# A change to a kernel

A Trainium2 kernel in raw Bass. Each change is traced through the code before it is run; then its result is given, and at the end why.

## The inputs

From the reference program:

~~~python
D_MODEL = 1024
BATCH = 1
SEQ = 256
DEPTH = 2
CTX_LEN = 256
GRID_W = 64
W_A = D_MODEL // 4
A_GROUPS = 4
A_CHUNK = 128
W_B = D_MODEL // 4
CONV_W = 3
HEAD_DIM = 64
W_C = D_MODEL // 2
N_HEADS = W_C // HEAD_DIM
N_KV = 2
WINDOW = 128
BLOCK = 128
MIX_WIDTH = W_A + W_B + W_C
ROPE_BASE = 10000.0
QUARTER = HEAD_DIM // 4
ATTN_SCALE = HEAD_DIM ** -0.5
EPS = 1e-6
SPLITS = (W_A, 2 * W_A, 2 * W_A + W_B, 2 * W_A + 2 * W_B, 2 * W_A + 3 * W_B,
          2 * W_A + 3 * W_B + W_C, 2 * W_A + 3 * W_B + W_C + N_KV * HEAD_DIM)
KV_START = 2 * W_A + 3 * W_B + W_C
IN_COLS = KV_START + 2 * N_KV * HEAD_DIM
N_EXPERTS = 16
N_GROUPS = 4
EXPERTS_PER_GROUP = N_EXPERTS // N_GROUPS
TOP_K = 2
D_EXPERT = 512
kernel_name = "hybrid_parallel_mixer_diffusion_trunk"
_drawn_inputs = setup_inputs
def setup_inputs(seed: int = 0) -> dict:
    key = jax.random.key(seed)
    ks = jax.random.split(key, 24)
    f32 = jnp.float32
    def nrm(k, shape, s):
        return jax.random.normal(k, shape, f32) * s
    return {
        "x": nrm(ks[0], (BATCH, SEQ, D_MODEL), 1.0),
        "c": nrm(ks[1], (BATCH, D_MODEL), 1.0),
        "ctx": nrm(ks[2], (BATCH, CTX_LEN, D_MODEL), 1.0),
        "c_ctx": nrm(ks[3], (D_MODEL,), 1.0),
        "w_mod": nrm(ks[4], (DEPTH, D_MODEL, 6 * D_MODEL), 0.5 * D_MODEL ** -0.5),
        "b_mod": nrm(ks[5], (DEPTH, 6 * D_MODEL), 0.02),
        "norm1_g": 1.0 + nrm(ks[6], (DEPTH, D_MODEL), 0.02),
        "norm2_g": 1.0 + nrm(ks[7], (DEPTH, D_MODEL), 0.02),
        "w_in": nrm(ks[8], (DEPTH, D_MODEL, IN_COLS), D_MODEL ** -0.5),
        "gmlp_g": 1.0 + nrm(ks[9], (DEPTH, W_A), 0.02),
        "w_s": nrm(ks[10], (DEPTH, A_GROUPS, A_CHUNK, A_CHUNK), A_CHUNK ** -0.5),
        "b_s": nrm(ks[11], (DEPTH, A_GROUPS, A_CHUNK), 0.02),
        "conv_w": nrm(ks[12], (DEPTH, CONV_W, W_B), CONV_W ** -0.5),
        "attn_sink": nrm(ks[13], (DEPTH, N_HEADS), 0.5),
        "w_out": nrm(ks[14], (DEPTH, MIX_WIDTH, D_MODEL), MIX_WIDTH ** -0.5),
        "router_w": nrm(ks[15], (D_MODEL, N_EXPERTS), D_MODEL ** -0.5),
        "router_b": nrm(ks[16], (N_EXPERTS,), 0.01),
        "w_gate": nrm(ks[17], (DEPTH, N_EXPERTS, D_MODEL, D_EXPERT), D_MODEL ** -0.5),
        "w_up": nrm(ks[18], (DEPTH, N_EXPERTS, D_MODEL, D_EXPERT), D_MODEL ** -0.5),
        "w_down": nrm(ks[19], (DEPTH, N_EXPERTS, D_EXPERT, D_MODEL), D_EXPERT ** -0.5),
        "final_g": 1.0 + nrm(ks[20], (D_MODEL,), 0.02),
    }
def setup_inputs(seed=0):
    import zlib
    import numpy as np
    out = dict(_drawn_inputs(seed))
    spreads = {}
    factors = {'gmlp_g': 6.049, 'b_s': 8.0, 'attn_sink': 21.756, 'final_g': 8.779}
    for name, (base, spread) in spreads.items():
        noise = np.random.default_rng([zlib.crc32(name.encode()), seed]).standard_normal(out[name].shape)
        drawn = base * np.exp(spread * noise) if base else spread * noise
        out[name] = __import__('jax').numpy.asarray(drawn.astype(out[name].dtype))
    for name, factor in factors.items():
        out[name] = (out[name] * factor).astype(out[name].dtype)
    return out
~~~

## The kernel

This version passes the check below. Parts that the changes do not touch are left out, as marked.

~~~python
from contextlib import ExitStack
import numpy as np
import concourse.bass as bass
from concourse import mybir
F32 = mybir.dt.float32
I32 = mybir.dt.int32
U32 = mybir.dt.uint32
ALU = mybir.AluOpType
ACT = mybir.ActivationFunctionType
AX = mybir.AxisListType.X
P = 128
MB = 1 << 20
EPS = 1e-6
GRID_W = 64
ROPE_BASE = 10000.0
SLOTS = 64
RING = 3
MASKED = -1e30
C_ID, C_COS, C_SIN, C_MASK, C_FOLD, C_COUNT = 0, 128, 256, 384, 640, 656
N_CONST = 664
R_BEFORE, R_ONES, R_PREFIX = 0, 128, 256
def shape_constants(head_dim):
# ... lines 23 to 30 left out
    consts = np.concatenate([
        np.eye(P), cos2[0], cos2[1], sin2[0], sin2[1],
        np.where(j > i, MASKED, 0.0), np.where(i > j, MASKED, 0.0),
        (i % 32 == np.arange(16)), np.tile(np.arange(8), (P, 1)),
    ], axis=1).astype(np.float32)
    return consts
def router_constants(n_experts):
    i, j = np.arange(P)[:, None], np.arange(P)[None, :]
    before = (np.arange(n_experts)[None, :] < np.arange(n_experts + 1)[:, None]).reshape(1, -1)
    return np.concatenate([i < j, np.ones((P, P)), np.tile(before, (P, 1))], axis=1).astype(np.float32)
class Stage:
    def __init__(self, sem, total):
        self.sem, self.total = sem, total
    def at(self, layer, n):
        return layer * self.total + n
class Window:
    def __init__(self, eng, limit):
        self.eng, self.limit, self.flying = eng, limit, []
    def room(self, nbytes):
        while self.flying and sum(n for n, _, _ in self.flying) + nbytes > self.limit:
            _, sem, value = self.flying.pop(0)
            self.eng.wait_ge(sem, value)
    def started(self, nbytes, sem, value):
        self.flying.append((nbytes, sem, value))
class Tally:
    def __init__(self, eng, sem):
        self.eng, self.sem, self.n = eng, sem, 0
    def inc(self, ins):
        ins.then_inc(self.sem, 1)
        self.n += 1
        return self.n
    def link(self, ins):
        self.eng.wait_ge(self.sem, self.inc(ins))
def hybrid_trunk(nc, x, c, ctx, c_ctx, w_mod, b_mod, norm1_g, norm2_g, w_in, gmlp_g, w_s, b_s,
                 conv_w, attn_sink, w_out, router_w, router_b, w_gate, w_up, w_down, final_g,
                 consts, rconsts, out):
    DEPTH, D, _ = w_mod.shape
    KD = D // P
    W_A = gmlp_g.shape[1]
    A_GROUPS = w_s.shape[1]
    NH = attn_sink.shape[1]
    HD = 64
    NKV = 2
    W_C = NH * HD
    W_B = conv_w.shape[2]
    COL_U, COL_V, COL_B, COL_C, COL_Z = 0, W_A, 2 * W_A, 2 * W_A + W_B, 2 * W_A + 2 * W_B
    COL_Q = 2 * W_A + 3 * W_B
    COL_K = COL_Q + W_C
    IN_COLS = w_in.shape[2]
    KV2 = IN_COLS - COL_K
    SCALE = HD ** -0.5
    NE = w_gate.shape[1]
    FE = w_gate.shape[3]
    KF = FE // P
    NX, NALL = 2, 4
    MODW = 6 * D
    NTILE = 2 * NALL * P // SLOTS + NE
    NP = 6 * DEPTH
    HK = KD // 2
    MQ = D // 4
    FIRST = 4
    NT = [NALL if l < DEPTH - 1 else NX for l in range(DEPTH)]
    es = ExitStack()
    with es:
        def sb(name, shape, dt=F32):
            return es.enter_context(nc.sbuf_tensor(name, shape, dt))
        def sem(name):
            return es.enter_context(nc.semaphore(name))
        def lsem(name):
            return [sem(f"{name}_{l}") for l in range(DEPTH)]
        mod_d = nc.dram_tensor("mod_rows", [DEPTH, 2, MODW], F32).ap()
        hsort = nc.dram_tensor("h_by_expert", [NTILE * SLOTS, D], F32).ap()
        ysort = nc.dram_tensor("y_by_expert", [NTILE * SLOTS, D], F32).ap()
        SLOT = 2 * KD * FE + KF * D
        big = sb("weight_ring", [P, RING * SLOT])
        xres = sb("residual", [P, NALL, D])
        ybuf = sb("conv_y", [P, D])
# ... lines 108 to 135 left out
        def slot(n, a=0, m=SLOT):
            return big[:, (n % RING) * SLOT + a:(n % RING) * SLOT + a + m]
        def wgate(n):
            return slot(n, 0, KD * FE).rearrange("p (k f) -> p k f", k=KD)
        def wup(n):
            return slot(n, KD * FE, KD * FE).rearrange("p (k f) -> p k f", k=KD)
        def wdown(n):
            return slot(n, 2 * KD * FE, KF * D).rearrange("p (k f) -> p k f", k=KF)
        def win(l, kind):
            off, n = KD * win_at[kind], cols_of[kind][1]
            return big[:, l * SLOT + off:l * SLOT + off + KD * n].rearrange("p (k f) -> p k f", k=KD)
        def wout(l):
            a = l * SLOT + KD * IN_COLS
            return big[:, a:a + KD * D].rearrange("p (k f) -> p k f", k=KD)
        def work(l, a, m):
            return slot(l + 2, a, m)
        def ht(l):
            return work(l, 0, 4096).rearrange("p (k t) -> p k t", k=KD)
        def mixt(l):
            return work(l, 4096, KD * NT[l] * P).rearrange("p (k t) -> p k t", k=KD)
        def scale2(l, s):
            return work(l, 2048 * s if NT[l] == NALL else 6144, 1024)
        def shift2(l, s):
            return work(l, (2048 * s if NT[l] == NALL else 6144) + 1024, 1024)
        def cz(l):
            return work(l, 8192, 1024).rearrange("p (j t) -> p j t", j=2)
        def ropet(l):
            return work(l, 9216, 768)
        sct = work(0, 9984, 256).rearrange("p (k m) -> p k m", k=KD)
        def hr(l, i):
            return work(l, 10240 + 1024 * i, 1024)
        def prob(l, i):
            return work(l, 10240 + 512 * i, 512)
        def probt(l, i):
            return work(l, 11264 + 512 * i, 512).rearrange("p (k q) -> p k q", k=4)
        def wmodbuf(m):
            a = {2: 2 * SLOT + 4096, 3: KD * win_at["b"]}.get(m, KD * IN_COLS + (m % 2) * HK * D)
            return big[:, a:a + HK * D].rearrange("p (k n) -> p k n", k=HK)
        def ybuf2(t, k):
            a = 4096 + 1024 * (2 * (t % 3) + k)
            return big[:, a:a + 1024]
        rt0 = 8192
        def chosen_experts(l):
            return work(l, rt0 + 896, (NALL + 1) * NE)
        def logit_quarters(l):
            return work(l, 9744, P)
        QW = W_C + 256
# ... lines 183 to 198 left out
        pb = [es.enter_context(nc.psum_tensor(f"bank{i}", [P, 512], F32)) for i in range(8)]
# ... lines 200 to 222 left out
        GROUPS = ['q', 'kv', 'v', 'c', 'z', 'b', 'u']
        s_win = {g: Stage(sem(f's_win_{g}'), 16) for g in GROUPS}
        s_wout = Stage(sem("s_wout"), 16)
        s_pj = Stage(sem("s_proj"), 20)
# ... lines 227 to 265 left out
        s_pre = Stage(sem("s_prefix"), 1)
        s_slot = Stage(sem("s_slot_numbers"), 1)
        s_pos = Stage(sem("s_pos"), 1)
        s_hz = sem('s_hsort_zero')
        s_scat = Stage(sem("s_scatter"), 128)
        GATE = (0, 2)
        s_we = [[sem(f"s_expert_{r}_{i}") for i in range(6)] for r in range(RING)]
        def weights_at(l, r, use):
            return (l * len(range(r, NE, RING)) + use) * 16
        s_hrow = lsem('s_hrow')
        s_hTp = lsem('s_hTp')
        s_hT = lsem('s_hT')
        s_gu = lsem('s_gateup')
        s_si = lsem('s_silu')
        s_a = lsem('s_a')
        s_at = lsem('s_aTp')
        s_aT = lsem('s_aT')
        s_d = lsem('s_down')
        s_y = lsem('s_y')
        s_yd = lsem('s_ystored')
        s_g2 = Stage(sem("s_g2"), 32)
        s_yg = [Stage(sem(f"s_ygather_{i}"), 64 if i == 0 else 32) for i in range(3)]
        s_yl = Stage(sem("s_ylow_scaled"), 4)
        s_comb = Stage(sem("s_combined"), 4)
        s_fg = sem('s_final_g')
        s_ssf = sem('s_ss_final')
        s_fin = sem('s_final')
        s_out = sem('s_out')
        s_r1, s_r2, s_vs, s_rv = (Stage(sem(n), 4) for n in ("s_root1", "s_root2", "s_vsum", "s_rootv"))
        s_rf = sem("s_root_final")
        s_yz = sem("s_ysort_rest")
        s_pl = sem("s_pool_chain")
        s_passed, s_pool_passed = sem("s_passed"), sem("s_pool_passed")
        s_dv = sem("s_dve_chain")
        s_ac = sem('s_act_chain')
        def proj_jobs(l):
            if l == 0:
                jobs = [("q", t, "A") for t in range(NT[l])] + [("kv", t, "V") for t in range(NALL)]
            else:
                jobs = [job for t in range(NALL) for job in ([("q", t, "A")] if t < NT[l] else []) + [("kv", t, "V")]]
            jobs += [("v", t, "A") for t in range(NT[l])]
            jobs += [("c", j, "A") for j in range(2)] + [("z", j, "V") for j in range(2)]
            jobs += [("b", j, "A") for j in range(2)] + [("u", j, "A") for j in range(2)]
            return jobs
        win_at = {"q": 0, "kv": W_C, "v": W_C + KV2, "c": W_C + KV2 + W_A, "z": W_C + KV2 + W_A + W_B,
                  "b": W_C + KV2 + W_A + 2 * W_B, "u": W_C + KV2 + W_A + 3 * W_B}
        MOD_JOBS = {0: 4, 1: 5, 2: 6, 3: 7, 5: 8, 7: 9, 9: 10, 11: 11, 12: 12, 13: 13, 14: 14, 15: 15,
                    16: 16, 17: 17, 18: 18, 19: 19}
        MOD_STEPS = {3: 20, 7: 21, 11: 22, 15: 23}
        def mod_bank(piece):
            return pb[piece if piece < 2 else 4 + piece % 2 if piece < 10 else 3]
        def turned(piece):
            return piece % 6 < 2
        def n_turned(upto):
            return sum(turned(n) for n in range(upto))
        def n_stored(upto):
            return sum(not turned(n) for n in range(upto))
        def evacuated(jobs, upto, eng):
            return sum(1 for j in jobs[:upto] if j[2] == eng)
        cols_of = {"q": (COL_Q, W_C), "kv": (COL_K, KV2), "v": (COL_V, W_A), "c": (COL_C, W_B),
                   "z": (COL_Z, W_B), "b": (COL_B, W_B), "u": (COL_U, W_A)}
        def steps(l):
            return [(t, h) for t in range(NT[l]) for h in range(NH)]
        def score_bank(i):
            return pb[(4, 5, 2)[i % 3]]
        def keys(t):
            return (0, 512) if t < NX else (256, 256)
        def pt_engine(i):
            return "A" if i % 2 == 0 else "V"
        def pt_count(i, eng):
            return i // 2 + 1 if eng == "A" else (i + 1) // 2
        MT_BIAS, MT_N1, MT_CONV = 0, 2 * KD, 3 * KD
        N_ROWS = 3 * KD + 6
        def mod_part(l, s, n):
            return mod_d[l, s, n * D:(n + 1) * D].partition_broadcast(P)
        block = es.enter_context(nc.Block())
        @block.sync
        def _(sp):
            def load_mod(m):
                l, n, kh = m // 12, m // 2 % 6, m % 2
                if m >= FIRST:
                    sp.wait_ge(s_modpe, m - 1 if m > FIRST + 1 else FIRST)
                window.room(2 * MB)
                window.started(2 * MB, s_wm[m % 4], 16 * (m // 4 + 1))
                sp.dma_start(wmodbuf(m), w_mod[l, kh * HK * P:(kh + 1) * HK * P, n * D:(n + 1) * D]
                             .rearrange("(k p) n -> p k n", p=P)).then_inc(s_wm[m % 4], 16)
            def load_win(l, g):
                c0, n = cols_of[g]
                window.room(n * 4 * D)
                window.started(n * 4 * D, s_win[g].sem, s_win[g].at(l, 16))
                sp.dma_start(win(l, g), w_in[l, :, c0:c0 + n].rearrange("(k p) n -> p k n", p=P)).then_inc(s_win[g].sem, 16)
            def load_wout(l):
                window.room(4 * MB)
                window.started(4 * MB, s_wout.sem, s_wout.at(l, 16))
                sp.dma_start(wout(l), w_out[l].rearrange("(k p) n -> p k n", p=P)).then_inc(s_wout.sem, 16)
            def load_small(l):
                sp.dma_start(ws_raw, w_s[l].rearrange("h p q -> p h q")).then_inc(s_small.sem, 16)
                for h in range(A_GROUPS):
                    r = 64 * (h % 2)
                    sp.dma_start(bsb[r:r + 64, h // 2, :], b_s[l, h].partition_broadcast(64)).then_inc(s_small.sem, 16)
                sp.dma_start(gvb[:, :], gmlp_g[l].partition_broadcast(P)).then_inc(s_small.sem, 16)
                sp.dma_start(sinkb[:, :], attn_sink[l].partition_broadcast(P)).then_inc(s_small.sem, 16)
                sp.dma_start(rows[0:MT_N1, :], b_mod[l, 0:2 * D].rearrange("(r p) -> r p", p=P)).then_inc(s_row.sem, 16)
                sp.dma_start(rows[MT_N1:MT_CONV, :], norm1_g[l].rearrange("(k p) -> k p", p=P)).then_inc(s_row.sem, 16)
                sp.dma_start(rows[MT_CONV:N_ROWS, :], conv_w[l].rearrange("w (j p) -> (w j) p", p=P)).then_inc(s_row.sem, 16)
            window = Window(sp, 4 * MB)
            def expert_parts(l, e, n):
                gate, up, down = (w_gate, wgate(n), KD), (w_up, wup(n), KD), (w_down, wdown(n), KF)
                for (w, d, k), hf in ((gate, 0), (up, 0), (gate, 1), (up, 1), (down, 0), (down, 1)):
                    rows_ = slice(hf * k // 2 * P, (hf + 1) * k // 2 * P)
                    src = (w[l, e, rows_, :].rearrange("(k p) n -> p k n", p=P) if isinstance(e, int)
                           else w[l, bass.ds(e, 1), rows_, :].rearrange("a (k p) n -> p (a k) n", p=P))
                    yield d[:, hf * k // 2:(hf + 1) * k // 2, :], src
            def load_expert(l, e, n, parts=range(6)):
                r = n % RING
                for i, (dst, src) in enumerate(expert_parts(l, e, n)):
                    if i not in parts:
                        continue
                    window.room(MB)
                    sp.dma_start(dst, src).then_inc(s_we[r][i], 16)
                    window.started(MB, s_we[r][i], weights_at(l, r, e // RING + 1))
            def load_expert_looped(l, e, n, use, first):
                r, q = n % RING, (n - 1) % RING
                before = use if n > l else use - 1
                for i, (dst, src) in enumerate(expert_parts(l, e, n)):
                    if i == 0:
                        sp.wait_ge(s_gu[l], first * 2)
                    elif i == 4:
                        sp.wait_ge(s_d[l], first)
                    if i < 3:
                        sp.wait_ge(s_we[q][i + 3], before * 16 + weights_at(l, q, 0))
                    else:
                        sp.wait_ge(s_we[r][i - 3], use * 16 + weights_at(l, r, 0))
                    sp.dma_start(dst, src).then_inc(s_we[r][i], 16)
            crow = work(0, 9216, 128)
            sp.dma_start(crow[0:KD, :], c.rearrange("a (k p) -> (a k) p", p=P)).then_inc(s_cvec, 16)
            sp.dma_start(crow[KD:2 * KD, :], c_ctx.rearrange("(k p) -> k p", p=P)).then_inc(s_cvec, 16)
            sp.dma_start(cst[:, :], consts).then_inc(s_const, 16)
            sp.dma_start(xres[:, 0:NX, :], x.rearrange("a (t p) d -> p (a t) d", p=P)).then_inc(s_x[0], 16)
            sp.dma_start(xres[:, NX:NALL, :], ctx.rearrange("a (t p) d -> p (a t) d", p=P)).then_inc(s_x[1], 16)
            load_mod(0)
            load_mod(1)
            load_small(0)
            load_mod(2)
            load_mod(3)
            load_win(0, "q")
            for l in range(DEPTH):
                for s in range(2):
                    sp.dma_start(mod_d[l, s, :], b_mod[l, :]).then_inc(s_binit, 16)
            load_win(0, "kv")
            sp.dma_start(rwb[:, :, :], router_w.rearrange("(k p) n -> p k n", p=P)).then_inc(s_rw, 16)
            sp.dma_start(rbb[:, :], router_b.partition_broadcast(P)).then_inc(s_rw, 16)
            m = FIRST
            for g in GROUPS[2:]:
                load_win(0, g)
                for _ in range(3):
                    load_mod(m)
                    m += 1
            load_mod(m)
            for l in range(DEPTH):
                sp.wait_ge(s_pj.sem, s_pj.at(l, 2 * NT[l] + NALL + 4))
                load_expert(l, 0, l)
                if l == 0:
                    for m in range(20, 24):
                        load_mod(m)
                    sp.wait_ge(s_modpe, 24)
                    load_wout(0)
                sp.wait_ge(s_pj.sem, s_pj.at(l, len(proj_jobs(l))))
                sp.wait_ge(s_conv.sem, s_conv.at(l, 2))
                sp.wait_ge(s_modw, 32 * n_stored(6 * l + 5))
                for s in range(NT[l] // 2):
                    dst = cz(l).rearrange("p j t -> p (j t)") if s == 0 else ybuf[:, :]
                    sp.dma_start(dst, mod_part(l, s, 2)).then_inc(s_g1.sem, 16)
                for s in range(NT[l] // 2):
                    sp.dma_start(scale2(l, s), mod_part(l, s, 4)).then_inc(s_a2.sem, 16)
                    sp.dma_start(shift2(l, s), mod_part(l, s, 3)).then_inc(s_a2.sem, 16)
                sp.wait_ge(s_gp.sem, s_gp.at(l, 2))
                sp.dma_start(vbuf[:, :], norm2_g[l].partition_broadcast(P)).then_inc(s_a2.sem, 16)
                sp.wait_ge(s_qtp.sem, s_qtp.at(l, NALL))
                sp.dma_start(work(l, 9216, 528), rconsts).then_inc(s_rc.sem, 16)
                load_expert(l, 1, l + 1, GATE)
                early = GATE if NT[l] < NALL else ()
                if early:
                    sp.wait_ge(s_gm.sem, s_gm.at(l, 4))
                    load_expert(l, 2, l + 2, early)
                sp.wait_ge(s_op.sem, s_op.at(l, 2 * NT[l]))
                load_expert(l, 1, l + 1, [i for i in range(6) if i not in GATE])
                sp.wait_ge(s_h2.sem, s_h2.at(l, NT[l]))
                sp.wait_ge(s_modw, 32 * n_stored(6 * l + 6))
                for s in range(NT[l] // 2):
                    sp.dma_start(vbuf[:, :] if s == 0 else ybuf[:, :], mod_part(l, s, 5)).then_inc(s_g2.sem, 16)
                sp.wait_ge(s_pos.sem, s_pos.at(l, 1))
                sp.wait_ge(s_hrow[l], 16)
                load_expert(l, 2, l + 2, [i for i in range(6) if i not in early])
                if l + 1 < DEPTH:
                    load_small(l + 1)
                with sp.Fori(0, (NE - 1) // RING - 1) as i:
                    for j in range(RING):
                        first = sp.value_load(tab[l][0:1, bass.ds(i * RING + (j + 1), 1)], min_val=0, max_val=NTILE)
                        load_expert_looped(l, i * RING + (RING + j), l + j, i + 2, first)
                window.flying = []
                first = sp.value_load(tab[l][0:1, NE - 3:NE - 2], min_val=0, max_val=NTILE)
                sp.wait_ge(s_d[l], first)
                load_expert(l, NE - 1, NE - 1 + l)
                if l + 1 < DEPTH:
                    first = sp.value_load(tab[l][0:1, NE - 2:NE - 1], min_val=0, max_val=NTILE)
                    sp.wait_ge(s_d[l], first)
                    for g in GROUPS[:5]:
                        load_win(l + 1, g)
                    sp.wait_ge(s_comb.sem, s_comb.at(l, NT[l]))
                    for g in GROUPS[5:]:
                        load_win(l + 1, g)
                    load_wout(l + 1)
                else:
                    sp.wait_ge(s_scat.sem, s_scat.at(l, 32 * NT[l]))
                    sp.dma_start(qtbuf[:, 0:D], final_g.partition_broadcast(P)).then_inc(s_fg, 16)
            for t in range(NX):
                sp.wait_ge(s_fin, t + 1)
                sp.dma_start(out[0, t * P:(t + 1) * P, :], hr(DEPTH - 1, t)).then_inc(s_out, 16)
            sp.wait_ge(s_out, 16 * NX)
        @block.gpsimd
        def _(pool):
            nc.gpsimd.memset(work(0, 9984, 256), 0.0).then_inc(s_sctz, 1)
            def store_mod(pieces):
                for n in pieces:
                    if turned(n):
                        continue
                    pool.wait_ge(s_mr, n + 1)
                    for s in range(2):
                        pool.dma_start(mod_d[n // 6, s, (n % 6) * D:(n % 6 + 1) * D].rearrange("(j n) -> j n", j=4),
                                       mrow[s:P:32, :], accum_op=ALU.add).then_inc(s_modw, 16)
            pl = Tally(pool, s_pl)
            def inv_root(dst, src, n):
                pl.link(nc.gpsimd.tensor_scalar(dst, src, 1.0 / n, EPS, ALU.mult, ALU.add))
                return nc.gpsimd.tensor_tensor(dst, dst, half, ALU.pow)
            half = st[:, 5, NALL:NALL + 1]
            pl.link(nc.gpsimd.memset(half, -0.5))
            for l in range(DEPTH):
                if l == 0:
                    nc.gpsimd.memset(qtbuf[:, 2048:4096], 0.0).then_inc(s_kz.sem, 1)
                for t in range(NALL):
                    pool.wait_ge(s_ss.sem, s_ss.at(l, t + 1))
                    inv_root(st[:, 1, t:t + 1], st[:, 0, t:t + 1], D).then_inc(s_r1.sem, 1)
                if l == 0:
                    pool.wait_ge(s_binit, 64)
                    store_mod(range(2, 4))
                for t in range(NT[l]):
                    pool.wait_ge(s_vs.sem, s_vs.at(l, t + 1))
                    inv_root(st[:, 5, t:t + 1], st[:, 4, t:t + 1], W_A).then_inc(s_rv.sem, 1)
                if l == 0:
                    store_mod(range(4, 10))
                    pool.wait_ge(s_pj.sem, s_pj.at(0, 20))
                    pool.wait_ge(s_kz.sem, s_kz.at(0, 1))
                    for n in range(NTILE):
                        pool.dma_start(hsort[n * SLOTS:(n + 1) * SLOTS, :], qtbuf[64:128, 2048:3072]).then_inc(s_hz, 16)
                    store_mod(range(10, 12))
                for t in range(NT[l]):
                    pool.wait_ge(s_ss2.sem, s_ss2.at(l, t + 1))
                    inv_root(st[:, 3, t:t + 1], st[:, 2, t:t + 1], D).then_inc(s_r2.sem, 1)
                if l == 0:
                    pool.wait_ge(s_hz, 16 * NTILE)
                pool.wait_ge(s_slot.sem, s_slot.at(l, 1))
                pool.sem_inc(s_pool_passed, 1)
                for t in range(NT[l]):
                    for k in range(2):
                        pool.indirect_dma_start(
                            out=hsort, out_offset=bass.IndirectOffsetOnAxis(ap=posi[:, k, t:t + 1].bitcast(U32), axis=0),
                            in_=h2[:, t, :], in_offset=None).then_inc(s_scat.sem, 16)
                pool.wait_ge(s_scat.sem, s_scat.at(l, 32 * NT[l]))
                pool.dma_start(hrow, hsort[0:SLOTS, :]).then_inc(s_hrow[l], 16)
                total = pool.value_load(tab[l][0:1, NE:NE + 1], min_val=NE, max_val=NTILE - 1)
                pool.wait_ge(s_hTp[l], 1)
                pool.dma_start(hrow, hsort[SLOTS:2 * SLOTS, :]).then_inc(s_hrow[l], 16)
                if l == 0:
                    lacking = pool.value_load(tab[l][0:1, NE + 1:NE + 2], min_val=1, max_val=NTILE - NE)
                    with pool.Fori(0, lacking) as i:
                        pool.dma_start(ysort[bass.ds((i * -1 + (NTILE - 1)) * SLOTS, SLOTS), :],
                                       hsort[bass.ds((i * -1 + (NTILE - 1)) * SLOTS, SLOTS), :]).then_inc(s_yz, 16)
                with pool.Fori(1, total) as T:
                    pool.wait_ge(s_hTp[l], T + 1)
                    pool.dma_start(hrow, hsort[bass.ds((T + 1) * SLOTS, SLOTS), :]).then_inc(s_hrow[l], 16)
                if l + 1 < DEPTH:
                    nc.gpsimd.memset(qtbuf[:, 2048:4096], 0.0).then_inc(s_kz.sem, 1)
                if l == 0:
                    pool.wait_ge(s_yz, lacking * 16)
                pool.wait_ge(s_hrow[l], total * 16 + 16)
                pool.wait_ge(s_yd[l], total * 32 + 32)
                pool.sem_inc(s_pool_passed, 1)
                for t in range(NT[l]):
                    if t >= 3:
                        pool.wait_ge(s_comb.sem, s_comb.at(l, t - 2))
                    for k in range(2):
                        pool.indirect_dma_start(
                            out=ybuf2(t, k), out_offset=None, in_=ysort,
                            in_offset=bass.IndirectOffsetOnAxis(ap=posi[:, k, t:t + 1].bitcast(U32), axis=0)).then_inc(s_yg[t % 3].sem, 16)
            for t in range(NX):
                pool.wait_ge(s_ssf, t + 1)
                inv_root(st[:, 1, t:t + 1], st[:, 0, t:t + 1], D).then_inc(s_rf, 1)
        @block.scalar
        def _(act):
            ac = Tally(act, s_ac)
            def copy_mod(piece):
                act.wait_ge(s_modpe, 2 * piece + 2)
                if piece and turned(piece - 1):
                    act.wait_ge(s_modt, n_turned(piece))
                elif piece:
                    act.wait_ge(s_modw, 32 * n_stored(piece))
                nc.scalar.copy(mrow[:, :], mod_bank(piece)[:, 0:MQ]).then_inc(s_mr, 1)
            def columns1(l, t):
                act.wait_ge(s_ta.sem, s_ta.at(l, 2 * t + 1))
                bank, s = pb[4 + (2 * t) % 4], t // NX
                if l == 0:
                    ins = nc.scalar.copy(ht(l)[:, 0:HK, t * P:(t + 1) * P], bank[:, :].rearrange("p (k t) -> p k t", k=HK))
                else:
                    for k in range(HK):
                        ins = nc.scalar.activation(ht(l)[:, k, t * P:(t + 1) * P], bank[:, k * P:(k + 1) * P], ACT.Identity,
                                                   scale=a1t[:, s, k:k + 1], bias=sht[:, s, k:k + 1])
                ins.then_inc(s_tA.sem, 1)
            def copy_turned(piece):
                act.wait_ge(s_modt, n_turned(piece + 1))
                nc.scalar.copy(modt[:, piece // 6, piece % 6, :, :].rearrange("p s (j b) -> p s j b", b=2),
                               mod_bank(piece)[:, 0:2 * P].rearrange("p (b j s) -> p s j b", b=2, j=4)[:, 0:2]).then_inc(s_modtc, 1)
            def scale_low(l, t):
                act.wait_ge(s_yg[t % 3].sem, s_yg[t % 3].at(l, 32 * (t // 3 + 1)))
                nc.scalar.activation(ybuf2(t, 0), ybuf2(t, 0), ACT.Copy, scale=wtk[:, 0, t:t + 1]).then_inc(s_yl.sem, 1)
            act.wait_ge(s_sctz, 1)
            act.wait_ge(s_ctp, 1)
            nc.scalar.activation(sct[:, :, 0:2], pb[0][:, 0:16].rearrange("p (s k) -> p k s", s=2), ACT.Silu).then_inc(s_sct, 1)
            for l in range(DEPTH):
                for t in range(NALL):
                    if l > 0:
                        act.wait_ge(s_comb.sem, s_comb.at(l - 1, t + 1))
                    elif t in (0, NX):
                        act.wait_ge(s_x[t // NX], 16)
                    if t >= 2:
                        act.wait_ge(s_ta.sem, s_ta.at(l, 2 * (t - 1)))
                    nc.scalar.activation(hr(l, t % 2), xres[:, t, :], ACT.Square, accum_out=st[:, 0, t:t + 1]).then_inc(s_ss.sem, 1)
                    if l > 0 and t == 0:
                        scale_low(l - 1, 2)
                        act.wait_ge(s_mt.sem, s_mt.at(l, 1))
                        columns1(l, 0)
                    elif l > 0 and t == 1:
                        scale_low(l - 1, 3)
                    elif t >= 1:
                        columns1(l, t - 1)
                columns1(l, NALL - 1)
                if l == 0:
                    for piece in range(2):
                        copy_mod(piece)
                        copy_turned(piece)
                    act.wait_ge(s_mt.sem, s_mt.at(l, 1))
                    act.wait_ge(s_tA.sem, s_tA.at(l, NALL))
                    for s in range(2):
                        for k in range(HK):
                            h = ht(l)[:, k, s * NX * P:(s + 1) * NX * P]
                            ins = nc.scalar.activation(h, h, ACT.Identity, scale=a1t[:, s, k:k + 1], bias=sht[:, s, k:k + 1])
                        ins.then_inc(s_hmA, 1)
                turning = None
                for n, (kind, i, eng) in enumerate(proj_jobs(l)):
                    if l == 0 and MOD_JOBS.get(n - 1, 0) % 2 == 1:
                        copy_mod(MOD_JOBS[n - 1] // 2)
                        turning = MOD_JOBS[n - 1] // 2 if turned(MOD_JOBS[n - 1] // 2) else None
                    if eng != "A":
                        if turning is not None:
                            copy_turned(turning)
                            turning = None
                        continue
                    act.wait_ge(s_pj.sem, s_pj.at(l, n + 1))
                    bank = pb[n % 4]
                    N = NT[l] * P
                    if kind == "q":
                        ins = nc.scalar.copy(qk[:, i, 0:W_C], bank[:, :])
                    elif kind == "v":
                        ins = nc.scalar.activation(vt[:, i, :], bank[:, 0:W_A], ACT.Gelu_apprx_tanh)
                    elif kind == "c":
                        ins = nc.scalar.copy(cz(l)[:, i, 0:N], bank[:, 0:N])
                    elif kind == "b":
                        ins = nc.scalar.copy(mixt(l)[:, 2 + i, 0:N], bank[:, 0:N])
                    else:
                        ins = nc.scalar.activation(mixt(l)[:, i, 0:N], bank[:, 0:N], ACT.Gelu_apprx_tanh)
                    ins.then_inc(s_pA.sem, 1)
                    if turning is not None:
                        copy_turned(turning)
                        turning = None
                if l == 0:
                    copy_mod(9)
                for t in range(NT[l]):
                    act.wait_ge(s_qtp.sem, s_qtp.at(l, t + 1))
                    nc.scalar.copy(qT[:, :, t * P:(t + 1) * P], pb[4 + 2 * (t % 2)][:, :].rearrange("p (b t) -> p b t", b=4)).then_inc(s_qtA.sem, 1)
                S = steps(l)
                def copy_pt(i):
                    if i >= 0 and pt_engine(i) == "A":
                        n = keys(S[i][0])[1]
                        act.wait_ge(s_pt.sem, s_pt.at(l, i + 1))
                        if i >= 2:
                            act.wait_ge(s_pv.sem, s_pv.at(l, i - 1))
                        nc.scalar.copy(probt(l, i % 2)[:, 0:n // P, :], pb[6 + i % 2][:, 0:n].rearrange("p (k q) -> p k q", q=P)).then_inc(s_ptA.sem, 1)
                def sink_prob(t):
                    act.wait_ge(s_esum.sem, s_esum.at(l, t + 1))
                    nc.scalar.activation(esink[:, :], esum[:, :], ACT.Exp).then_inc(s_es.sem, 1)
                for i, (t, h) in enumerate(S):
                    n = keys(t)[1]
                    act.wait_ge(s_nm.sem, s_nm.at(l, i + 1))
                    if i >= 2:
                        act.wait_ge(s_pt.sem, s_pt.at(l, i - 1))
                    if l == 0 and MOD_STEPS.get(i - 1, 0) % 2 == 1:
                        copy_mod(MOD_STEPS[i - 1] // 2)
                    if h == 1 and t >= 1:
                        sink_prob(t - 1)
                    if t >= 2 and h == 0:
                        act.wait_ge(s_on.sem, s_on.at(l, t - 1))
# ... lines 677 to 684 left out
                def quarters(t):
                    act.wait_ge(s_lq.sem, s_lq.at(l, t + 1))
                    if t >= 1:
                        act.wait_ge(s_lg.sem, s_lg.at(l, t))
                    nc.scalar.copy(logit_quarters(l), pb[0][:, 0:P]).then_inc(s_lqc.sem, 1)
# ... lines 690 to 705 left out
                with act.Fori(0, total) as T:
                    for hf in range(2):
                        act.wait_ge(s_gu[l], T * 2 + (hf + 1))
                        nc.scalar.activation(sg[:, hf * 256:(hf + 1) * 256], pb[hf][0:SLOTS, 0:256], ACT.Silu).then_inc(s_si[l], 1)
                    act.wait_ge(s_d[l], T + 1)
                    act.wait_ge(s_yd[l], T * 32 + 32)
                    nc.scalar.copy(ysb, pb[4][:, :]).then_inc(s_y[l], 1)
# ... lines 713 to 723 left out
        def _(pe):
# ... lines 725 to 727 left out
            def modulate(m):
                piece, kh = m // 2, m % 2
                pe.wait_ge(s_wm[m % 4], 16 * (m // 4 + 1))
                if kh == 0 and piece >= 2:
                    pe.wait_ge(s_mr, piece if piece == NP - 1 else piece - 1)
                    pe.wait_ge(s_modtc, n_turned(piece - 1))
                for k in range(HK):
                    for j in range(4):
                        mm = pe.matmul(mod_bank(piece)[32 * j:32 * j + 32, 0:MQ], sct[:, kh * HK + k, :],
                                       wmodbuf(m)[:, k, j * MQ:(j + 1) * MQ],
                                       start=(kh == 0 and k == 0), stop=(kh == 1 and k == HK - 1), tile_position=(0, 32 * j))
                mm.then_inc(s_modpe, 1)
            def turn_mod(piece):
                pe.wait_ge(s_mr, piece + 1)
                for b in range(2):
                    mm = pe.transpose(mod_bank(piece)[:, b * P:(b + 1) * P], mrow[:, b * P:(b + 1) * P], ident)
                mm.then_inc(s_modt, 1)
            for l in range(DEPTH):
                J = proj_jobs(l)
                def turn_small():
                    pe.wait_ge(s_row.sem, s_row.at(l, 48))
                    pe.transpose(pb[2][:, 0:N_ROWS], rows[0:N_ROWS, :], ident[0:N_ROWS, 0:N_ROWS]).then_inc(s_mtp.sem, 1)
                    pe.wait_ge(s_small.sem, s_small.at(l, 16 * 7))
                    for h in range(A_GROUPS):
                        mm = pe.transpose(pb[3][:, h * P:(h + 1) * P], ws_raw[:, h, :], ident)
                    mm.then_inc(s_wsp.sem, 1)
                def turn_h1(t):
                    pe.wait_ge(s_hr.sem, s_hr.at(l, t + 1))
                    for hf in range(2):
                        if t >= 2:
                            copied = s_tA if hf == 0 else s_tV
                            pe.wait_ge(copied.sem, copied.at(l, t - 1))
                        for k in range(4):
                            kk = 4 * hf + k
                            mm = pe.transpose(pb[4 + (2 * t + hf) % 4][:, k * P:(k + 1) * P], hr(l, t % 2)[:, kk * P:(kk + 1) * P], ident)
                        mm.then_inc(s_ta.sem, 1)
                def inputs_ready(t):
                    if l == 0:
                        pe.wait_ge(s_hmA, t // NX + 1)
                        pe.wait_ge(s_hmV, t // NX + 1)
                    else:
                        pe.wait_ge(s_tA.sem, s_tA.at(l, t + 1))
                        pe.wait_ge(s_tV.sem, s_tV.at(l, t + 1))
# ... lines 771 to 782 left out
                for n, (kind, i, _) in enumerate(J):
# ... lines 784 to 798 left out
                    N = cols_of[kind][1]
# ... lines 800 to 842 left out
                S = steps(l)
                def score(i):
                    t, h = S[i]
                    k0, n = keys(t)
                    if i >= 3:
                        pe.wait_ge(s_ex.sem, s_ex.at(l, i - 2))
                    pe.matmul(score_bank(i)[:, 0:n], qT[:, h // 2, t * P:(t + 1) * P], kz[:, h % 2, h // 4, k0:k0 + n],
                              start=True, stop=True).then_inc(s_sc.sem, 1)
                def turn(i):
                    t, h = S[i]
                    n = keys(t)[1]
                    pe.wait_ge(s_ex.sem, s_ex.at(l, i + 1))
                    if i >= 2:
                        e = pt_engine(i - 2)
                        copied = s_ptA if e == "A" else s_ptV
                        pe.wait_ge(copied.sem, copied.at(l, pt_count(i - 2, e)))
                    for k in range(n // P):
                        mm = pe.transpose(pb[6 + i % 2][:, k * P:(k + 1) * P], prob(l, i % 2)[:, k * P:(k + 1) * P], ident)
                    mm.then_inc(s_pt.sem, 1)
# ... lines 862 to 876 left out
                def turn_out(t):
                    pe.wait_ge(s_on.sem, s_on.at(l, t + 1))
                    if t >= 2:
                        pe.wait_ge(s_om.sem, s_om.at(l, t - 1))
                    for b in range(4):
                        mm = pe.transpose(pb[2 + t % 2][:, b * P:(b + 1) * P], qk[:, t, b * P:(b + 1) * P], ident)
                    mm.then_inc(s_ot.sem, 1)
# ... lines 884 to 902 left out
                def out_job(n):
                    t, hf = n // 2, n % 2
                    if n >= 2:
                        pe.wait_ge(s_og.sem, s_og.at(l, n - 1))
                    for k in range(KD):
                        mm = pe.matmul(pb[2 + n % 2][:, :], mixt(l)[:, k, t * P:(t + 1) * P], wout(l)[:, k, hf * 512:(hf + 1) * 512],
                                       start=(k == 0), stop=(k == KD - 1))
                    mm.then_inc(s_op.sem, 1)
                def turn_h2(t):
                    pe.wait_ge(s_h2.sem, s_h2.at(l, t + 1))
                    for hf in range(2):
                        if t >= 2:
                            copied = s_h2A if hf == 0 else s_h2V
                            pe.wait_ge(copied.sem, copied.at(l, t - 1))
                        for k in range(4):
                            kk = 4 * hf + k
                            mm = pe.transpose(pb[4 + 2 * (t % 2) + hf][:, k * P:(k + 1) * P], h2[:, t, kk * P:(kk + 1) * P], ident)
                        mm.then_inc(s_h2p.sem, 1)
                def logits(t):
                    pe.wait_ge(s_rw, 32)
                    pe.wait_ge(s_h2A.sem, s_h2A.at(l, t + 1))
                    pe.wait_ge(s_h2V.sem, s_h2V.at(l, t + 1))
                    if t >= 1:
                        pe.wait_ge(s_lqc.sem, s_lqc.at(l, t))
                    for k in range(KD):
                        j = k % 4
                        mm = pe.matmul(pb[0][32 * j:32 * j + NE, 0:P], rwb[:, k, :], hr(l, t % 2)[:, k * P:(k + 1) * P],
                                       start=(k < 4), stop=(k >= 4), tile_position=(0, 32 * j))
                    mm.then_inc(s_lq.sem, 1)
                def fold(t):
                    pe.wait_ge(s_lqc.sem, s_lqc.at(l, t + 1))
                    pe.matmul(pb[1][:, t * NE:(t + 1) * NE], logit_quarters(l), cst[:, C_FOLD:C_FOLD + NE],
                              start=True, stop=True).then_inc(s_lg.sem, 1)
# ... lines 936 to 950 left out
                W = (NT[l] + 1) * NE
# ... lines 952 to 956 left out
                def turn_rows():
                    for k in range(KD):
                        mm = pe.transpose(pb[5][:, k * SLOTS:(k + 1) * SLOTS], hrow[:, k * P:(k + 1) * P], ident[0:SLOTS, 0:SLOTS])
                    mm.then_inc(s_hTp[l], 1)
                def tile(T, n, use):
                    def arrived(part):
                        pe.wait_ge(s_we[n % RING][part], use * 16 + weights_at(l, n % RING, 0))
                    pe.wait_ge(s_hT[l], T + 1)
                    def gate_up(hf, ks):
                        for k in ks:
                            if hf == 0 and k % HK == 0:
                                arrived(2 * (k // HK))
                                arrived(2 * (k // HK) + 1)
                            for r, w in ((0, wgate(n)), (1, wup(n))):
                                mm = pe.matmul(pb[hf][64 * r:64 * r + 64, 0:256], hTe[:, k, :], w[:, k, hf * 256:(hf + 1) * 256],
                                               start=(k == 0), stop=(k == KD - 1), tile_position=(0, 64 * r))
                        if k == KD - 1:
                            mm.then_inc(s_gu[l], 1)
                    def turn_a(hf):
                        pe.wait_ge(s_a[l], T * 2 + (hf + 1))
                        pe.sem_inc(s_passed, 1)
                        for k in range(2):
                            mm = pe.transpose(pb[2 + hf][:, k * SLOTS:(k + 1) * SLOTS], ae[:, (2 * hf + k) * P:(2 * hf + k + 1) * P],
                                              ident[0:SLOTS, 0:SLOTS])
                        mm.then_inc(s_at[l], 1)
                    def down(hf):
                        pe.wait_ge(s_aT[l], T * 2 + (hf + 1))
                        arrived(4 + hf)
                        for k in (2 * hf, 2 * hf + 1):
                            for r in range(2):
                                mm = pe.matmul(pb[4][64 * r:64 * r + 64, :], aTe[:, k, :], wdown(n)[:, k, r * 512:(r + 1) * 512],
                                               start=(k == 0), stop=(k == KF - 1), tile_position=(0, 64 * r))
                        return mm
# ... lines 990 to 999 left out
                    mm = down(1)
                    mm.then_inc(s_d[l], 1)
                def expert(e, use, n):
                    lo = pe.value_load(tab[l][0:1, bass.ds(e, 1)], min_val=0, max_val=NTILE)
                    hi = pe.value_load(tab[l][0:1, bass.ds(e + 1, 1)], min_val=0, max_val=NTILE)
                    with pe.Fori(lo, hi) as T:
                        tile(T, n, use)
                pe.wait_ge(s_hrow[l], 16)
                pe.wait_ge(s_pos.sem, s_pos.at(l, 1))
                turn_rows()
                with pe.Fori(0, (NE - 1) // RING) as i:
                    for j in range(RING):
                        expert(i * RING + j, i + 1, l + j)
                expert(NE - 1, (NE - 1) // RING + 1, NE - 1 + l)
        @block.vector
        def _(dve):
            dv = Tally(dve, s_dv)
            link = dv.link
            V = nc.vector
            def rows1(l, t):
                dve.wait_ge(s_r1.sem, s_r1.at(l, t + 1))
                if t >= 2:
                    dve.wait_ge(s_ta.sem, s_ta.at(l, 2 * (t - 1)))
                V.tensor_scalar(hr(l, t % 2), xres[:, t, :], st[:, 1, t:t + 1], None, ALU.mult).then_inc(s_hr.sem, 1)
# ... lines 1024 to 1036 left out
            def columns1(l, t):
                dve.wait_ge(s_ta.sem, s_ta.at(l, 2 * t + 2))
                bank, s = pb[4 + (2 * t + 1) % 4], t // NX
                if l == 0:
                    ins = V.tensor_copy(ht(l)[:, HK:KD, t * P:(t + 1) * P], bank[:, :].rearrange("p (k t) -> p k t", k=HK))
                else:
                    for k in range(HK):
                        kk = HK + k
                        ins = V.tensor_scalar(ht(l)[:, kk, t * P:(t + 1) * P], bank[:, k * P:(k + 1) * P],
                                              a1t[:, s, kk:kk + 1], sht[:, s, kk:kk + 1], ALU.mult, ALU.add)
                ins.then_inc(s_tV.sem, 1)
            def combine(l, t):
                dve.wait_ge(s_yg[t % 3].sem, s_yg[t % 3].at(l, 32 * (t // 3 + 1)))
                dve.wait_ge(s_yl.sem, s_yl.at(l, t + 1))
                lo, hi = ybuf2(t, 0), ybuf2(t, 1)
                g2 = vbuf[:, :] if t < NX else ybuf[:, :]
                link(V.scalar_tensor_tensor(out=lo, in0=hi, scalar=wtk[:, 1, t:t + 1], in1=lo, op0=ALU.mult, op1=ALU.add))
                link(V.tensor_tensor(lo, lo, g2, ALU.mult))
                V.tensor_tensor(xres[:, t, :], xres[:, t, :], lo, ALU.add).then_inc(s_comb.sem, 1)
                dve.wait_ge(s_comb.sem, s_comb.at(l, t + 1))
            for l in range(DEPTH):
                J = proj_jobs(l)
                N = NT[l] * P
# ... lines 1060 to 1088 left out
                def norm_v(t):
                    link(V.tensor_tensor(yc_flat[:, 0:W_A], vt[:, t, :], vt[:, t, :], ALU.mult))
                    V.tensor_reduce(st[:, 4, t:t + 1], yc_flat[:, 0:W_A], AX, ALU.add).then_inc(s_vs.sem, 1)
                    dve.wait_ge(s_rv.sem, s_rv.at(l, t + 1))
                    V.scalar_tensor_tensor(out=vt[:, t, :], in0=vt[:, t, :], scalar=st[:, 5, t:t + 1], in1=gvb[:, :],
                                           op0=ALU.mult, op1=ALU.mult).then_inc(s_vn.sem, 1)
                    dve.wait_ge(s_vn.sem, s_vn.at(l, t + 1))
# ... lines 1096 to 1149 left out
                S = steps(l)
                dve.wait_ge(s_nsink.sem, s_nsink.at(l, 1))
                def copy_pt(i):
                    if i >= 0 and pt_engine(i) == "V":
                        n = keys(S[i][0])[1]
                        dve.wait_ge(s_pt.sem, s_pt.at(l, i + 1))
                        if i >= 2:
                            dve.wait_ge(s_pv.sem, s_pv.at(l, i - 1))
                        V.tensor_copy(probt(l, i % 2)[:, 0:n // P, :], pb[6 + i % 2][:, 0:n].rearrange("p (k q) -> p k q", q=P)).then_inc(s_ptV.sem, 1)
                def normalise(t):
                    dve.wait_ge(s_pv.sem, s_pv.at(l, NH * (t + 1)))
                    dve.wait_ge(s_ex.sem, s_ex.at(l, NH * (t + 1)))
                    dve.wait_ge(s_es.sem, s_es.at(l, t + 1))
                    link(V.tensor_tensor(rden[:, :], rsum[:, t % 2, :], esink[:, :], ALU.add))
                    link(V.reciprocal(rden[:, :], rden[:, :]))
                    o3 = qk[:, t, 0:W_C].rearrange("p (h d) -> p h d", h=NH)
                    V.tensor_tensor(o3, pb[t % 2][:, :].rearrange("p (h d) -> p h d", h=NH),
                                    rden[:, :].unsqueeze(2).broadcast_to([P, NH, HD]), ALU.mult).then_inc(s_on.sem, 1)
                    dve.wait_ge(s_on.sem, s_on.at(l, t + 1))
# ... lines 1169 to 1192 left out
                def rows2(t):
                    s = t // NX
                    dve.wait_ge(s_r2.sem, s_r2.at(l, t + 1))
                    link(V.scalar_tensor_tensor(out=h2[:, t, :], in0=xres[:, t, :], scalar=st[:, 3, t:t + 1], in1=scale2(l, s),
                                                op0=ALU.mult, op1=ALU.mult))
                    V.tensor_tensor(h2[:, t, :], h2[:, t, :], shift2(l, s), ALU.add).then_inc(s_h2.sem, 1)
                def columns2(t):
                    dve.wait_ge(s_h2p.sem, s_h2p.at(l, 2 * t + 2))
                    if t >= 2:
                        dve.wait_ge(s_lq.sem, s_lq.at(l, t - 1))
                    V.tensor_copy(hr(l, t % 2)[:, 512:1024], pb[5 + 2 * (t % 2)][:, :]).then_inc(s_h2V.sem, 1)
# ... lines 1204 to 1219 left out
                T_, B = NT[l], NT[l] * NE // 4
                W = NT[l] * NE
# ... lines 1222 to 1234 left out
                def rank(dst, src, nb):
                    c4 = cmp_[:, 0:nb * 16].rearrange("p (b i j) -> p b i j", i=4, j=4)
                    v = src[:, 0:nb * 4].rearrange("p (b j) -> p b j", j=4)
                    for i in range(4):
                        if i > 0:
                            ins = V.tensor_tensor(c4[:, :, i, 0:i], v[:, :, i:i + 1].broadcast_to([P, nb, i]), v[:, :, 0:i], ALU.is_gt)
                        if i < 3:
                            ins = V.tensor_tensor(c4[:, :, i, i + 1:4], v[:, :, i:i + 1].broadcast_to([P, nb, 3 - i]), v[:, :, i + 1:4], ALU.is_ge)
                    link(ins)
                    link(V.tensor_reduce(dst[:, 0:nb * 4].rearrange("p (b j) -> p b j", j=4), c4.rearrange("p b i j -> p b j i"),
                                         AX, ALU.add))
# ... lines 1246 to 1287 left out
                def copy_rows(count):
                    dve.wait_ge(s_hTp[l], count)
                    V.tensor_copy(hTe, pb[5][:, :].rearrange("p (k s) -> p k s", k=KD)).then_inc(s_hT[l], 1)
# ... lines 1291 to 1321 left out
_INS = ["x", "c", "ctx", "c_ctx", "w_mod", "b_mod", "norm1_g", "norm2_g", "w_in", "gmlp_g", "w_s", "b_s", "conv_w",
        "attn_sink", "w_out", "router_w", "router_b", "w_gate", "w_up", "w_down", "final_g"]
_OUTS = [((1, 256, 1024), "float32")]
def kernel(**inputs):
# ... lines 1326 to 1334 left out
    for name, a in given.items():
        arrays[f"in_{name}_dram"] = a
        args.append(nc.dram_tensor(f"in_{name}_dram", a.shape, _mybir.dt.from_np(a.dtype), kind="ExternalInput").ap())
    for i, (shape, dtype) in enumerate(_OUTS):
        dt = _mybir.dt.from_np(_np.dtype(dtype))
        args.append(nc.dram_tensor(f"out_{i}_dram", shape, dt, kind="ExternalOutput").ap())
# ... lines 1341 to 1345 left out
~~~

## The check

Each version is built for the chip and then run in the instruction-level simulator with its race detector on. The run must end, and the outputs must be finite and agree with the reference within bounds. A version can fail by a data race, a semaphore race, a deadlock, NaN or inf, wrong values, a read of memory that it has not written, or a refusal by the build. The simulator fills memory that was never written with NaN and refuses most reads of bytes that still belong to an earlier tile.

## Change 1, to the kernel above

~~~diff
--- before.py
+++ after.py
@@ -463,17 +463,17 @@
                     for j in range(RING):
                         first = sp.value_load(tab[l][0:1, bass.ds(i * RING + (j + 1), 1)], min_val=0, max_val=NTILE)
                         load_expert_looped(l, i * RING + (RING + j), l + j, i + 2, first)
-                window.flying = []
                 first = sp.value_load(tab[l][0:1, NE - 3:NE - 2], min_val=0, max_val=NTILE)
-                sp.wait_ge(s_d[l], first)
-                load_expert(l, NE - 1, NE - 1 + l)
+                load_expert_looped(l, NE - 1, NE - 1 + l, (NE - 1) // RING + 1, first)
                 if l + 1 < DEPTH:
+                    window.flying = [(MB, s_we[(NE - 1 + l) % RING][i], weights_at(l, (NE - 1 + l) % RING, (NE - 1) // RING + 1))
+                                     for i in range(3, 6)]
                     first = sp.value_load(tab[l][0:1, NE - 2:NE - 1], min_val=0, max_val=NTILE)
                     sp.wait_ge(s_d[l], first)
-                    for g in GROUPS[:5]:
+                    for g in GROUPS[:3]:
                         load_win(l + 1, g)
                     sp.wait_ge(s_comb.sem, s_comb.at(l, NT[l]))
-                    for g in GROUPS[5:]:
+                    for g in GROUPS[3:]:
                         load_win(l + 1, g)
                     load_wout(l + 1)
                 else:
~~~

### Trace

1. The diff has one file and one run of lines in the sync block, per layer.
   - `window.flying = []` before the last expert goes.
   - The wait `sp.wait_ge(s_d[l], first)` plus `load_expert(l, NE - 1, NE - 1 + l)` becomes `load_expert_looped(l, NE - 1, NE - 1 + l, (NE - 1) // RING + 1, first)`. It touches the ring slot of expert 15 and `s_gu`, `s_d`, `s_we`.
   - Under `l + 1 < DEPTH`, `window.flying` is set to three entries on `s_we[(NE - 1 + l) % RING][3..5]`.
   - The groups loaded before the `s_comb` wait shrink from five to three, and `c`, `z` move after it.

2. Numbers. NE = 16, RING = 3, KD = 8, KF = 4, FE = 512, so `SLOT` = 2·8·512 + 4·1024 = 12288. The ring is 36864 columns. In layer 0, expert e sits in slot e % 3: 12 in slot 0, 13 in slot 1, 14 in slot 2, 15 in slot 0.

3. Is slot 0 free when expert 15 is written? `first` is `tab[l][.., 13]`, which PE uses as `hi` for expert 12. The new helper waits `s_gu[l] >= first * 2` before part 0 and `s_d[l] >= first` before part 4. Parts 0 to 3 are gate and up halves, read by `gate_up`, which increments `s_gu` twice per tile; parts 4 and 5 are down halves, released by `s_d`. Both waits cover expert 12, so overwriting is ordered.

4. Operands. `e` is the Python integer 15, so `expert_parts` takes the `isinstance(e, int)` branch. `use` = 15 // 3 + 1 = 6, and `first` is a loaded register value as in the loop. The arguments are legal.

5. The pacing waits of the helper: does the previous expert's count exist? The lines are `r, q = n % RING, (n - 1) % RING` and `before = use if n > l else use - 1`, then for i < 3 `sp.wait_ge(s_we[q][i + 3], before * 16 + weights_at(l, q, 0))`.
   - First looped trip, i = 0, j = 0, layer 0: n = 0, not above l, use = 2, before = 1, q = 2. The wait is `s_we[2][3] >= 16`, met by expert 2.
   - j = 1: n = 1, before = 2, q = 0, so `s_we[0][3] >= 32`, met by expert 3.
   - Last trip, i = 3, j = 2: expert 14, n = 2, use = 5, before = 5, q = 1, wait 80, met by expert 13, the fifth user of slot 1.
   The test `n > l` therefore tells j = 0 apart only because the loop passes `n = l + j`.

6. New call, layer 0: n = 15, l = 0, so `n > l` holds and before = use = 6. r = 0 and q = 14 % 3 = 2. At i = 0 the wait is `s_we[2][3] >= 6 * 16 + weights_at(0, 2, 0)` = 96 + 0 = 96.

7. How high can `s_we[2][3]` go? Its users in layer 0 are experts 2, 5, 8, 11 and 14. Expert 2 comes from `load_expert`; the others from `sp.Fori(0, 4)` with j = 2. Each adds 16, so the total is 5 · 16 = 80. That matches `len(range(2, 16, 3))` = 5 in `weights_at`. The next increment on that semaphore is a layer 1 load, issued later on this same SP stream. SP is the stream that waits, so 96 is out of reach. The DMA semaphore rises by 16 per completed transfer, as the Trainium skill's DMA page states, and none is pending.

8. Who depends on SP here? No part of expert 15 has been issued. PE waits in `arrived` for `s_we[0][0] >= 96`, which needs expert 15, the sixth user of slot 0, whenever that expert owns a tile. The printed definition `NTILE = 2 * NALL * P // SLOTS + NE` fits one per expert, but the table's values are left out. In any case SP itself never passes, and the final stores to `out` are behind it.

9. Remaining places. `win(1, ..)` starts at 12288; q, kv and v take slot offsets 0 to 8192 of slot 1, c and z 8192 to 12288. The wait on `tab[.., 14]` frees expert 13, so q, kv and v are covered, and c and z merely go later. Groups b and u reach slot 2 after `s_comb`, as before.

10. The new `window.flying` entries: r = 0, target `weights_at(0, 0, 6)` = 96, which the six users of slot 0 would reach. That list is consistent, but execution does not get there.

11. Weighing: overwriting and the moved groups are ordered. The wait of 96 on a semaphore that tops out at 80 is met in layer 0 on every schedule, before any other effect. Left-out lines could change this only by incrementing `s_we[2][3]`. The forecast is that the sync engine stops for ever at the first part of expert 15 and the run hangs.

Verdict before the run: it deadlocks (chance of passing: 3 in 100).

### Result

The version deadlocked.

~~~text
DeadlockException: Deadlock detected!
simulate(): machine quiescent with 8 timeline(s) still parked — deadlock:
  Core 0: SP waits for an instruction of its own.
  The program has branches, so an instruction said to be still to come may never run.
  Core 0: SP is stuck at I-372 (DMACopy, kernel.py:399): s_expert_2_3 (Sem200) is 80 and must be >= 96. SP I-446 (DMACopy, kernel.py:385) would add 16, but comes 42 instructions after this wait, on the same engine; 1 more instruction would add to it.
  Core 0: PE is stuck at I-3276 (EventSemaphore, just before kernel.py:971): s_expert_0_0 (Sem185) is 80 and must be >= 96. SP I-372 (DMACopy, kernel.py:399) would add 16, but SP is stuck at it; 2 more instructions would add to it.
  Core 0: DVE is stuck at I-4968 (TensorTensor, kernel.py:1297): s_silu_0 (Sem211) is 44 and must be >= 45. ACT I-1312 (Activation, kernel.py:709) adds 1 on each pass of its loop, and ACT is stuck in that loop at I-1312; 1 more instruction would add to it.
  Core 0: ACT is stuck at I-1312 (Activation, kernel.py:709): s_gateup_0 (Sem209) is 44 and must be >= 45. PE I-3294 (Matmult, kernel.py:971) would add 1, but comes 17 instructions after I-3276, where PE is stuck; 1 more instruction would add to it.
  Core 0: PL is stuck at I-857 (EventSemaphore, just before kernel.py:558): s_ystored_0 (Sem223) is 736 and must be >= 768. ACT I-1335 (DMACopy, kernel.py:715) adds 16 on each pass of its loop, and ACT is stuck in that loop 
~~~

## Trying a fix

Steps 6 and 7 found it: SP's `s_expert_2_3` at 80, needing 96, is their `s_we[2][3]`, while PE at `s_expert_0_0`, 80 of 96, only awaits expert 15. The call's `NE - 1 + l` misselects `before`; it needs the loop's numbering `l + j`, same slot.

~~~diff
--- before.py
+++ after.py
@@ -465,5 +465,5 @@
                         load_expert_looped(l, i * RING + (RING + j), l + j, i + 2, first)
                 first = sp.value_load(tab[l][0:1, NE - 3:NE - 2], min_val=0, max_val=NTILE)
-                load_expert_looped(l, NE - 1, NE - 1 + l, (NE - 1) // RING + 1, first)
+                load_expert_looped(l, NE - 1, l + (NE - 1) % RING, (NE - 1) // RING + 1, first)
                 if l + 1 < DEPTH:
                     window.flying = [(MB, s_we[(NE - 1 + l) % RING][i], weights_at(l, (NE - 1 + l) % RING, (NE - 1) // RING + 1))
~~~

`(NE - 1) % RING` is 0, so `n` equals `l` and `before` is 5. The waits become 80 on slot 2 in layer 0 and 80 + 96 = 176 on slot 0 in layer 1, both reached by expert 14. The destination slot is unchanged modulo `RING`, and so are the three window entries at 96. The remaining risk is a fault around the later `c` and `z` loads in left-out lines, which the hang hid; it looks small. Chance of passing: 92 in 100.

The patched version passed the check.

The run confirms that the patched version ends with accepted outputs in the simulator; it was not run on a chip. The patch cures the fault: the helper's waits stay, and its pacing waits before parts 0 to 2 now ask for counts that expert 14 reaches. Nothing of the change is given up: the pacing, the `window.flying` entries and the later `c` and `z` loads all remain. The printed lines show no other call of the helper outside its loop.

## Why change 1 failed

The rule is the code's own arithmetic: `before = use if n > l else use - 1` gives the preceding expert's use count when `n` is `l + j` with `j` from 0 to `RING - 1`, and one use too many when `n` is `l` plus a positive multiple of `RING`, as `NE - 1 + l` is here. A wait for at least a count can pass only if increments that add up to it can come before it. Before the change, `load_expert` took `NE - 1 + l` safely, because it used `n` only modulo `RING` and paced itself by counts of transfers already started. On a chip the wait would equally never be met (not run).

The trace in hindsight. Steps 6 and 7 decided it, and the message gives their two numbers. Step 8 left open whether expert 15 owns a tile, since the table's values are left out; the message settles it for layer 0, with PE stopped in `arrived` for that expert's weights and ACT, still in its loop over `total` tiles, waiting for one tile more (`s_gateup_0` at 44, needing 45). Steps 9 and 10, on the moved groups and the new `window.flying` list, were not reached in the failing run; the patched version keeps both and passes.

To carry over. When a helper written for a loop is called once more outside it, recompute each branch that depends on an argument's form, here `n > l` with `n = l + j`. Then compare each wait with the total its semaphore can reach by that point.
